# A change to a kernel

A Trainium2 kernel in raw Bass. Each change is traced through the code before it is run; then its result is given, and at the end why.

## The inputs

From the reference program:

~~~python
D_MODEL = 1024
BATCH = 1
SEQ = 256
DEPTH = 2
N_MIXERS = 2
N_RET_LAYERS = (DEPTH + 1) // 2
N_CONV_LAYERS = DEPTH // 2
RET_HEADS = D_MODEL // 256
RET_QK_DIM = D_MODEL // RET_HEADS
RET_V_DIM = 2 * D_MODEL // RET_HEADS
RET_CHUNK = 128
ROPE_BASE = 10000.0
CONV_WIDTH = 31
FF_DIM = 7 * D_MODEL // 2
N_EXPERTS = 8
TOP_K = 2
EPS = 1e-6
kernel_name = "hybrid_retention_conformer_moe"
_drawn_inputs = setup_inputs
def setup_inputs(seed: int = 0) -> dict:
    key = jax.random.key(seed)
    ks = jax.random.split(key, 20)
    f32 = jnp.float32
    D, F, E = D_MODEL, FF_DIM, N_EXPERTS
    ret_in = 2 * RET_HEADS * RET_QK_DIM + 2 * RET_HEADS * RET_V_DIM
    ret_v = RET_HEADS * RET_V_DIM
    def nrm(k, shape, fan_in):
        return jax.random.normal(k, shape, f32) * (fan_in ** -0.5)
    def gain(k, shape):
        return 1.0 + 0.02 * jax.random.normal(k, shape, f32)
    def bias(k, shape):
        return 0.02 * jax.random.normal(k, shape, f32)
    return {
        "x": jax.random.normal(ks[0], (BATCH, SEQ, D), f32),
        "positions": jnp.broadcast_to(jnp.arange(SEQ, dtype=jnp.int32)[None, :], (BATCH, SEQ)),
        "norm_mix_g": gain(ks[1], (DEPTH, D)),
        "norm_ffn_g": gain(ks[2], (DEPTH, D)),
        "final_norm_g": gain(ks[3], (D,)),
        "ret_w_in": nrm(ks[4], (N_RET_LAYERS, D, ret_in), D),
        "ret_w_out": nrm(ks[5], (N_RET_LAYERS, ret_v, D), ret_v),
        "conv_w_pw1": nrm(ks[6], (N_CONV_LAYERS, D, 2 * D), D),
        "conv_b_pw1": bias(ks[7], (N_CONV_LAYERS, 2 * D)),
        "conv_w_dw": nrm(ks[8], (N_CONV_LAYERS, CONV_WIDTH, D), CONV_WIDTH),
        "conv_b_dw": bias(ks[9], (N_CONV_LAYERS, D)),
        "conv_ln_g": gain(ks[10], (N_CONV_LAYERS, D)),
        "conv_ln_b": bias(ks[11], (N_CONV_LAYERS, D)),
        "conv_w_pw2": nrm(ks[12], (N_CONV_LAYERS, D, D), D),
        "conv_b_pw2": bias(ks[13], (N_CONV_LAYERS, D)),
        "ffn_w_gu": nrm(ks[14], (N_RET_LAYERS, D, 2 * F), D),
        "ffn_w_down": nrm(ks[15], (N_RET_LAYERS, F, D), F),
        "moe_w_router": nrm(ks[16], (N_CONV_LAYERS, D, E), D),
        "moe_w_gu": nrm(ks[17], (N_CONV_LAYERS, E, D, 2 * F), D),
        "moe_w_down": nrm(ks[18], (N_CONV_LAYERS, E, F, D), F),
    }
def setup_inputs(seed=0):
    import zlib
    import numpy as np
    out = dict(_drawn_inputs(seed))
    spreads = {}
    factors = {'final_norm_g': 9.07,
     'conv_b_pw1': 3.942,
     'conv_ln_g': 2.844,
     'conv_ln_b': 6.661,
     'conv_b_pw2': 4.827}
    for name, (base, spread) in spreads.items():
        noise = np.random.default_rng([zlib.crc32(name.encode()), seed]).standard_normal(out[name].shape)
        drawn = base * np.exp(spread * noise) if base else spread * noise
        out[name] = __import__('jax').numpy.asarray(drawn.astype(out[name].dtype))
    for name, factor in factors.items():
        out[name] = (out[name] * factor).astype(out[name].dtype)
    return out
~~~

## The kernel

This version passes the check below. Parts that the changes do not touch are left out, as marked.

~~~python
import numpy as np
import concourse.bass as bass
from concourse import mybir
from contextlib import ExitStack
SEQ, D, P = 256, 1024, 128
TILES = SEQ // P
HEADS, DQK, DV = 4, 256, 512
FF, NE = 3584, 8
TAPS = 31
EPS = 1e-6
BANK = 512
DC = D // P
RAW, SPLIT = 6, 3
BLK = 2048
STEPS = FF // BANK
STEP_BLOCKS = 6
B_OUT = 2 * (6 * D // BANK)
B_FFN = B_OUT + 2 * D // 256
B_PW1 = B_FFN + STEPS * STEP_BLOCKS
B_PW2 = B_PW1 + 8
B_MOE = B_PW2 + 4
# ... lines 22 to 24 left out
MOE_BLOCKS = STEPS * STEP_BLOCKS
# ... lines 26 to 28 left out
SOLO, MAINS, SIDE = 3, 4, 7
# ... lines 30 to 33 left out
def trunk(nc, x, positions, norm_mix_g, norm_ffn_g, final_norm_g, ret_w_in, ret_w_out, conv_w_pw1,
# ... lines 35 to 39 left out
    with ctx:
        ctx.enter_context(nc.allow_non_contiguous_dma(reason="small vectors"))
        cursor = [(nc.sbuf_base + 63) // 64 * 64]
        def at(name, shape, dt, where=None):
            size = int(np.prod(shape[1:])) * 4
            off = cursor[0] if where is None else where
            if where is None:
                cursor[0] += (size + 63) // 64 * 64
            assert off + size <= nc.sbuf_usable_end, (name, off + size)
            return nc.alloc_sbuf_tensor_at(name, shape, dt, offset=off)
        raw = [at(f"raw{i}", [P, BLK], f32) for i in range(RAW)]
        whi = [at(f"whi{i}", [P, BLK], f32r) for i in range(SPLIT)]
        wlo = [at(f"wlo{i}", [P, BLK], f32r) for i in range(SPLIT)]
# ... lines 53 to 61 left out
        ident, earlier, ones, iota, fold, share = (mats[:, i, :] for i in range(6))
# ... lines 63 to 68 left out
        rstd = at("rstd", [P, 2], f32)
        lnv = at("lnv", [P, 2, 2], f32)
# ... lines 71 to 102 left out
        conv_at = stage_at + 16384
        sig = at("sig", [P, 4, SEQ], f32, conv_at)
# ... lines 105 to 121 stand in the diff
        wr = at("wr", [P, DC, NE], f32, m_at + 20992)
        route = at("route", [P, NE * NE + 2 * NE], f32, m_at + 26048)
        perm = at("perm", [P, NE, NE], f32, m_at + 20992)
        sorted4 = at("sorted4", [P, 4, NE], f32, m_at + 21504)
        lg = at("lg", [P, TILES, NE], f32, m_at + 21504)
        srt = at("srt", [P, TILES, 8], f32, m_at + 21568)
        lgT = at("lgT", [NE, SEQ], f32, m_at + 21632)
        w64 = at("w64", [P, 2, TILES, 64], f32, m_at + 21632)
# ... lines 130 to 135 left out
        zeros = at("zeros", [P, BANK], f32r, m_at + 24000)
        z_rows = nc.dram_tensor("z_rows", (SEQ + 1, D), f32, kind="Internal").ap()
# ... lines 138 to 153 left out
        xb1 = at("xb1", [P, DC, 2 * P], f32r, z_at)
        acc = at("acc", [P, D], f32, m_at + 12288)
        side_hid = at("side_hid", [P, TILES, BANK], f32, conv_at + 4096)
        side_hT = at("side_hT", [P, 4, TILES, 2 * P], f32r, conv_at + 8192)
# ... lines 158 to 160 left out
        bank = [ctx.enter_context(nc.psum_tensor(f"bank{i}", [P, BANK], f32)) for i in range(8)]
# ... lines 162 to 167 stand in the diff
        L = {n: sem(f"ld_{n}") for n in ("x0", "x1", "pos", "gain0", "gain1", "gain2", "gain3", "gain4", "mats", "ident",
# ... lines 169 to 219 left out
        lnb_ps = sem("lnb_ps")
# ... lines 221 to 228 stand in the diff
        lg_max = sem("lg_max")
# ... lines 230 to 233 left out
        moe_set = sem("moe_set")
# ... lines 235 to 239 left out
        gather_ps = sem("gather_ps")
# ... lines 241 to 250 left out
        zn_done = sem("zn_done")
        z_stored = sem("z_stored")
# ... lines 253 to 257 left out
        onehot0_done = sem("onehot0_done")
        wr_done = sem("wr_done")
        lgT_ps = sem("lgT_ps")
# ... lines 261 to 293 left out
        def taps_to(chunk):
            return sum(c <= chunk for c, k in PE_TAPS)
# ... lines 296 to 298 left out
        SIDE_BANKS = [bank[1], bank[3]]
# ... lines 300 to 305 stand in the diff
            return eng.value_load(plan[0:1, 0, bass.ds(e, 1)], min_val=0, max_val=3)
        def wide_before(eng, e):
            return eng.value_load(plan[0:1, 1, bass.ds(e, 1)], min_val=0, max_val=4)
        block = ctx.enter_context(nc.Block())
        @block.sync
        def _(sp):
# ... lines 312 to 321 stand in the diff
                return w[bass.ds(row, 256), :].rearrange("(c p) n -> p c n", p=P)
            for n in range(12):
                for half in range(2):
                    load(2 * n + half, cols(ret_w_in[0], half, n * BANK))
                if n == 0:
                    sp.dma_start(posi[:, :], positions[0].rearrange("(t p) -> p t", p=P)).then_inc(L["pos"], 16)
                    sp.dma_start(freq[:, :], c_freq.partition_broadcast(P)).then_inc(L["freq"], 16)
                    for i, w in enumerate((conv_b_dw, conv_ln_g, conv_ln_b)):
                        sp.dma_start(small[i * DC:(i + 1) * DC, :], w[0].rearrange("(c p) -> c p", p=P)).then_inc(L["small"], 16)
                    sp.dma_start(small[3 * DC:5 * DC, :], conv_b_pw1[0].rearrange("(c p) -> c p", p=P)).then_inc(L["small"], 16)
                    sp.dma_start(small[5 * DC:6 * DC, :], norm_ffn_g[1].rearrange("(c p) -> c p", p=P)).then_inc(L["small"], 16)
# ... lines 333 to 349 left out
            for b in range(8):
                q, half = b // 2, b % 2
                sp.wait_ge(lo_done, B_PW1 + b - RAW + 1)
                slot_ = (B_PW1 + b) % RAW
                for g in range(2):
                    col = g * D + q * QUARTER
                    sp.dma_start(raw[slot_][:, :].rearrange("p (c g n) -> p c g n", c=4, g=2)[:, :, g, :],
                                 conv_w_pw1[0, half * 512:(half + 1) * 512, col:col + QUARTER]
                                 .rearrange("(c p) n -> p c n", p=P)).then_inc(arrived[slot_], 16)
            for r in range(4):
                load(B_PW2 + r, rows(conv_w_pw2[0], r * 256))
            def expert(w, e):
                return w[0, bass.ds(e, 1), :, :].rearrange("a k n -> (a k) n")
# ... lines 363 to 371 stand in the diff
            solo(0, 0)
            sp.wait_ge(order_done, 1)
            with sp.Fori(1, SOLO) as e:
                solo(expert_at(e), e)
# ... lines 376 to 414 left out
        def _(pool):
# ... lines 416 to 455 left out
            nc.gpsimd.dma_start(z_rows[SEQ:SEQ + 1, :].rearrange("o (a n) -> (o a) n", a=2),
                                zeros[0:2, :].bitcast(f32)).then_inc(table_set, 16)
# ... lines 458 to 473 left out
            def fetch(buffer, place, tile):
                return nc.gpsimd.indirect_dma_start(
                    out=xg[:, buffer, :], out_offset=None, in_=z_rows,
                    in_offset=bass.IndirectOffsetOnAxis(ap=row_of[:, place, tile:tile + 1], axis=0))
            pool.wait_ge(z_stored, 32)
            for place in range(1, SIDE):
                pool.wait_ge(ohT_ps, place)
                if place > 1:
                    pool.wait_ge(rows_in, 16 * (place - 1))
                    pool.wait_ge(rows2_in, 16 * min(place - 1, SOLO - 1))
                fetch(0, place, 0).then_inc(rows_in, 16)
# ... lines 485 to 493 stand in the diff
        def _(act):
# ... lines 495 to 499 left out
            act.dma_start(mats[:, 0, :], c_mats[:, 0, :]).then_inc(L["ident"], 16)
            act.dma_start(gains[0:1, 0, :], norm_mix_g[0:1, :]).then_inc(L["gain0"], 16)
            act.dma_start(mats[:, 1:6, :], c_mats[:, 1:6, :]).then_inc(L["mats"], 16)
            def squares(k, tiles=range(TILES)):
                for t in tiles:
# ... lines 505 to 507 left out
                    else:
# ... lines 509 to 522 stand in the diff
                        act.wait_ge(zT_done, 4 * k + 2 * t + q + 1)
                        nc.scalar.activation(xh[:, 4 * q:4 * q + 4, t, :],
                                             bank[2 * t + q][:, :].rearrange("p (c n) -> p c n", c=4),
                                             ACT.Copy).then_inc(xh_done, 1)
# ... lines 527 to 541 left out
            for n in range(1, 12):
                hi(2 * n)
                hi(2 * n + 1)
                if n == 1:
                    act.wait_ge(small_ps, 1)
                    nc.scalar.activation(smallT[:, :], bank[4][:, 256:304], ACT.Copy).then_inc(small_sb, 1)
                    nc.scalar.activation(wdwT[:, :], bank[4][:, 0:248], ACT.Copy).then_inc(small_sb, 1)
# ... lines 549 to 560 left out
            def gate(h):
                for t in range(TILES):
                    act.wait_ge(o_free, 2 * h + t + 1)
                    act.wait_ge(gr_rstd, h + 1)
                    nc.scalar.activation(o[:, h, t, :], o[:, h, t, :], ACT.Copy,
                                         scale=gr[:, 1, 2 * h + t:2 * h + t + 1]).then_inc(gated, 1)
# ... lines 567 to 610 left out
            def step(base, s, six):
                hi(base, six)
                hi(base + 1, six)
                hTh_evac(s, TILES)
                hi(base + 2, six)
                hi(base + 3, six)
                hi(base + 4, six)
                silu(s, base + 2 + 6 * six, TILES, True)
                hi(base + 5, six)
# ... lines 620 to 658 left out
            def build(m):
# ... lines 660 to 662 left out
                nc.scalar.activation(diag[:, m % 8, :], ident, ACT.Copy,
                                     scale=wdwT[:, k * DC + c:k * DC + c + 1]).then_inc(diag_done, 1)
# ... lines 665 to 685 left out
            for t in range(TILES):
                act.wait_ge(lnr_done, 1)
                nc.scalar.activation(diag[:, t, :], ident, ACT.Copy, scale=lnv[:, 1, t:t + 1]).then_inc(lnd_done, 1)
            for c in range(DC):
                act.wait_ge(yn_done, c + 1)
                own(nc.scalar.activation(y[:, c, :], y[:, c, :], ACT.Silu, bias=smallT[:, 2 * DC + c:2 * DC + c + 1],
                                         scale=smallT[:, DC + c:DC + c + 1]))
                nc.scalar.activation(xh[:, c, :, :], y[:, c, :].rearrange("p (t n) -> p t n", t=TILES), ACT.Copy).then_inc(vh_done, 1)
# ... lines 694 to 696 left out
            for t in range(TILES):
# ... lines 698 to 700 left out
                nc.scalar.activation(hT32[:, 0:4, t * P:(t + 1) * P],
                                     bank[2 * t][:, :].rearrange("p (c n) -> p c n", c=4), ACT.Copy).then_inc(hT32_done, 1)
            squares(3, (1,))
            for t in range(TILES):
                act.wait_ge(lgT_ps, t + 1)
                nc.scalar.activation(lgT[:, t * P:(t + 1) * P], bank[4 + t][0:NE, 0:P], ACT.Copy).then_inc(lgT_done, 1)
# ... lines 707 to 718 stand in the diff
                    nc.scalar.activation(xh[:, 4 * q:4 * q + 4, 0, :], banks[q][:, :].rearrange("p (c n) -> p c n", c=4),
                                         ACT.Copy).then_inc(xeh_done, 1)
            def xh_gathered2(n):
                act.wait_ge(gather2_ps, n + 1)
                for q in range(2):
                    last = nc.scalar.activation(xh[:, 4 * q:4 * q + 4, 1, :],
                                                bank[2 + q][:, :].rearrange("p (c n) -> p c n", c=4), ACT.Copy)
                last.then_inc(xeh2_done, 1)
            def ohT_evac(e, tiles):
                act.wait_ge(ohT_ps, e + 1)
                nc.scalar.activation(onehotT[:, 0:tiles, :],
                                     bank[6][:, 0:tiles * SEQ].rearrange("p (s n) -> p s n", s=tiles),
                                     ACT.Copy).then_inc(ohT_done, 1)
            def y_hi(used):
                act.wait_ge(pe_done, used)
                for n in range(2):
                    nc.scalar.activation(yh[:, 0, n * BANK:(n + 1) * BANK], DOWN[0][n][:, :], ACT.Copy).then_inc(yh_done, 1)
            def y_hi2(used):
                act.wait_ge(pe_done, used)
                for n in range(2):
                    last = nc.scalar.activation(yh[:, 1, n * BANK:(n + 1) * BANK], DOWN[1][n][:, :], ACT.Copy)
# ... lines 740 to 757 stand in the diff
                    hi(B_MOE + 8, six + i)
                    silu(done + 1 + i, B_MOE + 6 + 6 * (six + i), tiles)
# ... lines 760 to 765 stand in the diff
                act.wait_ge(hid_done, 2 * s)
                act.wait_ge(hT_ps, 2 * s)
                nc.scalar.activation(gate_in, bank[0][:, :], ACT.Copy).then_inc(silu_done, 1)
            def up_out(before):
                act.wait_ge(pe_done, before)
                nc.scalar.activation(up_in, bank[2][:, :], ACT.Copy).then_inc(hid_done, 1)
# ... lines 772 to 775 left out
            def hidT_hi(s):
                act.wait_ge(hid_done, 2 * s)
# ... lines 778 to 784 stand in the diff
                gate_out(done, B_MOE + 2 + 6 * six)
                hi(B_MOE + 4, six)
                hi(B_MOE + 5, six)
# ... lines 788 to 794 stand in the diff
                    hi(B_MOE + 8, six + i)
                    gate_out(done + 1 + i, B_MOE + 6 + 6 * (six + i))
                    hi(B_MOE + 9, six + i)
                    hi(B_MOE + 10, six + i)
# ... lines 799 to 804 stand in the diff
                nc.scalar.activation(side_hid[:, 1, :], SIDE_BANKS[1][:, :], ACT.Copy).then_inc(gate1_out, 1)
# ... lines 806 to 868 left out
            def side_y_hi():
                act.wait_ge(side_done, 1)
                act.wait_ge(tile1_free, 2 * MAINS)
                for n in range(2):
                    nc.scalar.activation(yh[:, 0, n * BANK:(n + 1) * BANK], SIDE_DOWN[0][n][:, :], ACT.Copy).then_inc(yh_done, 1)
                nc.scalar.activation(yh[:, 1, :], acc[:, :], ACT.Copy).then_inc(side_yh_done, 1)
            def last_round(kind):
# ... lines 876 to 880 left out
                with act.Fori(1, 3) as j:
                    plain_step(s + 4 + j, kind, six + j)
                hidden_hi(s + STEPS, kind)
            def main_onehotT_out(i):
# ... lines 885 to 899 stand in the diff
                with act.Else():
# ... lines 901 to 905 left out
                hi(B_MOE + MOE_BLOCKS, STEPS * e)
                xh_gathered(e + 1)
# ... lines 908 to 913 stand in the diff
            with act.If(need_of(act, SOLO) < 1):
# ... lines 915 to 924 left out
            nc.scalar.activation(onehotT[:, 0, :], bank[5][:, 0:SEQ], ACT.Copy).then_inc(ohT_done, 1)
            act.wait_ge(side_ohT_ps, 1)
            nc.scalar.activation(side_onehotT[:, :, :], bank[4][:, :].rearrange("p (s n) -> p s n", s=2),
                                 ACT.Copy).then_inc(side_ohT_done, 1)
            act.wait_ge(side_gather_ps, 1)
            for q in range(4):
                for t, xb in enumerate((xb0, xb1)):
                    nc.scalar.activation(xb[:, 2 * q:2 * q + 2, 0:P], SIDE_ROWS[q][:, :, t, :],
                                         ACT.Copy).then_inc(side_xh_done, 1)
# ... lines 934 to 956 left out
            y_hi(B_MOE + MOE_BLOCKS * NE)
            squares(4)
        @block.vector
        def _(dve):
            seq = [0]
            def own(ins):
                seq[0] += 1
# ... lines 964 to 971 stand in the diff
                nc.vector.tensor_scalar(ms[:, t:t + 1], ss[:, t:t + 1], 1.0 / D, EPS, ALU.mult, ALU.add).then_inc(ms_done, 1)
            def normalise(k, t, halves=(0, 1)):
                dve.wait_ge(L[f"gain{k}"], 16)
                dve.wait_ge(rstd_done, 2 * k + t + 1)
                for h in halves:
                    cols = slice(h * BANK, (h + 1) * BANK)
                    nc.vector.scalar_tensor_tensor(z[:, t, cols], res[:, t, cols], rstd[:, t:t + 1],
# ... lines 979 to 985 left out
            def xl_evac(k, tiles=range(TILES)):
                for t in tiles:
                    for q in range(2):
                        dve.wait_ge(xh_done, 4 * k + 2 * t + q + 1)
                        nc.vector.tensor_tensor(xl[:, 4 * q:4 * q + 4, t, :],
                                                bank[2 * t + q][:, :].rearrange("p (c n) -> p c n", c=4),
                                                xh[:, 4 * q:4 * q + 4, t, :].bitcast(f32),
                                                ALU.subtract).then_inc(xl_done, 1)
# ... lines 994 to 1029 left out
            def rope(n):
# ... lines 1031 to 1033 left out
                for t in range(TILES):
                    src = bank[2 * (n % 3) + t][:, :].rearrange("p (a d) -> p a d", a=4)
# ... lines 1036 to 1162 left out
            def step(base, s, six):
                lo(base, six)
                lo(base + 1, six)
                hTl_evac(s, TILES)
                for b in range(2, 6):
                    lo(base + b, six)
                hidden_scaled(s, base + 4 + 6 * six)
# ... lines 1170 to 1201 left out
            count = [0]
# ... lines 1203 to 1298 left out
            before = route[:, 0:64].rearrange("p (a b) -> p a b", a=NE)
# ... lines 1300 to 1327 left out
            dve.wait_ge(moe_set, 5)
            for t in range(TILES):
                place = rk[:, 5, t, :]
# ... lines 1331 to 1333 left out
                last = nc.vector.tensor_tensor(slot[:, 0:NE, 2 * t + 1, 1], place, planf[:, 4, :], ALU.add)
            own(last)
            def first_onehot(tile):
                for h in range(2):
                    for t in range(TILES):
                        at_ = tile * P + h * HALF
                        last = nc.vector.tensor_scalar(onehot[:, t, at_:at_ + HALF], iota[:, h * HALF:(h + 1) * HALF],
# ... lines 1341 to 1350 stand in the diff
            nc.vector.tensor_copy(rk[:, 6, 1, :], iota[:, 0:NE])
            own(nc.vector.tensor_tensor(planf[:, 5, :], count, route[:, 64:64 + NE], ALU.add))
            own(nc.vector.tensor_tensor(planf[:, 0, 0:1], planf[:, 0, 0:1], planf[:, 1, 0:1], ALU.add))
            nc.vector.tensor_tensor(plan[:, 0, 1:2], planf[:, 0, 0:1], planf[:, 2, 0:1], ALU.add).then_inc(plan_done, 1)
            def xl_gathered(e, banks=bank):
                for q in range(2):
                    dve.wait_ge(xeh_done, 2 * e + q + 1)
                    nc.vector.tensor_tensor(xl[:, 4 * q:4 * q + 4, 0, :], banks[q][:, :].rearrange("p (c n) -> p c n", c=4),
                                                   xh[:, 4 * q:4 * q + 4, 0, :].bitcast(f32), ALU.subtract).then_inc(xel_done, 1)
# ... lines 1360 to 1378 left out
            def later_slots():
# ... lines 1380 to 1386 left out
                for t in range(TILES):
                    place = sorted4[:, t, 1:NE]
# ... lines 1389 to 1410 left out
            def xl_gathered2(n):
                dve.wait_ge(xeh2_done, n + 1)
                for q in range(2):
                    last = nc.vector.tensor_tensor(xl[:, 4 * q:4 * q + 4, 1, :],
                                                   bank[2 + q][:, :].rearrange("p (c n) -> p c n", c=4),
                                                   xh[:, 4 * q:4 * q + 4, 1, :].bitcast(f32), ALU.subtract)
                last.then_inc(xel2_done, 1)
            def y_lo(e):
                for n in range(2):
                    dve.wait_ge(yh_done, 2 * e + n + 1)
                    cols = slice(n * BANK, (n + 1) * BANK)
                    nc.vector.tensor_tensor(yl[:, 0, cols], DOWN[0][n][:, :], yh[:, 0, cols].bitcast(f32),
                                            ALU.subtract).then_inc(yl_done, 1)
            def y_lo2(n2):
                dve.wait_ge(y2h_done, n2 + 1)
                for n in range(2):
                    cols = slice(n * BANK, (n + 1) * BANK)
                    last = nc.vector.tensor_tensor(yl[:, 1, cols], DOWN[1][n][:, :], yh[:, 1, cols].bitcast(f32), ALU.subtract)
                last.then_inc(y2l_done, 1)
            def accumulate(e, banks=SCAT, share_at=None, halves=(0, 1)):
                for n in halves:
                    dve.wait_ge(scat_ps, 2 * e + n + 1)
                    for t in range(TILES):
                        cols = slice(n * BANK, (n + 1) * BANK)
                        last = nc.vector.scalar_tensor_tensor(res[:, t, cols], banks[2 * t + n][:, :],
# ... lines 1436 to 1439 left out
                            last.then_inc(res_done, 1)
# ... lines 1441 to 1464 stand in the diff
                dve.wait_ge(silu_done, 2 * s + 2)
                nc.vector.tensor_tensor(hidT, bank[2][:, 0:2 * P].rearrange("p (c n) -> p c n", c=4), gateT,
                                        ALU.mult).then_inc(hid_done, 1)
            def hidT_lo(s):
                dve.wait_ge(hTh_done, s)
                nc.vector.tensor_tensor(hT[:, :, 0, P:P + HALF], hidT, hT[:, :, 0, HALF:P].bitcast(f32),
# ... lines 1471 to 1477 stand in the diff
                    accumulate(e)
# ... lines 1479 to 1485 stand in the diff
                    lo(B_MOE + 8, six + i)
                    lo(B_MOE + 9, six + i)
# ... lines 1488 to 1493 stand in the diff
                    hidT_lo(s)
# ... lines 1495 to 1559 left out
            def side_y_lo():
                for n in range(2):
                    dve.wait_ge(yh_done, 2 * SIDE + n + 1)
                    cols = slice(n * BANK, (n + 1) * BANK)
                    nc.vector.tensor_tensor(yl[:, 0, cols], SIDE_DOWN[0][n][:, :], yh[:, 0, cols].bitcast(f32),
                                            ALU.subtract).then_inc(yl_done, 1)
                dve.wait_ge(side_yh_done, 1)
                nc.vector.tensor_tensor(yl[:, 1, :], acc[:, :], yh[:, 1, :].bitcast(f32), ALU.subtract).then_inc(side_yl_done, 1)
# ... lines 1568 to 1596 left out
            later_plan()
            lo(B_MOE + 3)
# ... lines 1599 to 1605 stand in the diff
                with dve.Else():
                    with dve.If(need > 1):
# ... lines 1608 to 1610 left out
                lo(B_MOE + MOE_BLOCKS, STEPS * e)
# ... lines 1612 to 1618 stand in the diff
            accumulate(SOLO)
# ... lines 1620 to 1662 left out
        def _(pe):
# ... lines 1664 to 1874 left out
            def chunk_turn(t, kind, banks=bank[2:4], of=hid):
                for c in range(4):
                    dst, src = banks[t][:, c * P:(c + 1) * P], of[:, t, c * P:(c + 1) * P]
# ... lines 1878 to 1912 left out
            def step(base, s, first=False, six=0):
                pe.wait_ge(silu_done, 2 * s)
                columns(base, bank[0:2], 0, six=six)
                columns(base + 1, bank[0:2], 1, six=six)
                pe.wait_ge(hTl_done, s)
                columns(base + 2, bank[2:4], 0, six=six)
                columns(base + 3, bank[2:4], 1, six=six)
                rows(base + 4, hTh, hTl, 0, first, False, six)
                rows(base + 5, hTh, hTl, 2, False, False, six)
                hT_turn(s)
# ... lines 1923 to 2027 left out
            for t in range(TILES):
# ... lines 2029 to 2033 left out
                last.then_inc(lgT_ps, 1)
# ... lines 2035 to 2038 left out
            def keep_busy(products):
                for _ in range(products):
                    nc.tensor.matmul(bank[7][:, :], zeros[:, 0:P], zeros[:, :], start=True, stop=True)
            pe.wait_ge(moe_set, 5)
            keep_busy(6)
            pe.wait_ge(sel_done, 1)
            nc.tensor.matmul(bank[5][:, 0:3 * NE], earlier,
                             rk[:, 4:6, :, :].rearrange("p i t e -> p (i t e)")[:, 0:3 * NE], start=True, stop=False)
# ... lines 2047 to 2076 stand in the diff
                                               ident)
                    if c == 3 and halfway is not None:
                        last.then_inc(halfway, 1)
                return last
            def side_gather():
                pe.wait_ge(side_rows_in, 32)
                for c in range(DC):
# ... lines 2084 to 2093 left out
            def scatter(e, tiles, banks=SCAT, back=onehotT, halves=(0, 1)):
                for n in halves:
                    cols = slice(n * BANK, (n + 1) * BANK)
                    pe.wait_ge(yl_done, 2 * e + n + 1)
                    for t in range(TILES):
                        for s in range(tiles):
                            dst, where = banks[2 * t + n][:, :], back[:, s, t * P:(t + 1) * P]
# ... lines 2101 to 2103 left out
            def scatter_before(e):
                with pe.If(need_before(pe, e) > 1):
                    pe.wait_ge(y2l_done, wide_before(pe, e))
# ... lines 2107 to 2127 left out
            def expert(e, need):
# ... lines 2129 to 2139 left out
                with pe.If(need > 1):
                    pe.wait_ge(xel2_done, wide_before(pe, e) + 1)
# ... lines 2142 to 2173 left out
                turn_rows(0, bank[0:2], gather_ps).then_inc(gather_ps, 1)
# ... lines 2175 to 2182 stand in the diff
                need = need_of(pe, e)
                opening_gates(e, need)
                expert(e, need)
            def main_columns(base, dst, half, need, six):
                pe.wait_ge(hi_done, base + 1 + 6 * six)
# ... lines 2188 to 2198 left out
            def main_rows(base, first_chunk, stop, need, six):
                pe.wait_ge(hi_done, base + 1 + 6 * six)
# ... lines 2201 to 2346 left out
def constants():
# ... lines 2348 to 2366 left out
    first = np.where(e == 0, 1000, 0)
# ... lines 2368 to 2386 left out
~~~

## The check

Each version is built for the chip and then run in the instruction-level simulator with its race detector on. The run must end, and the outputs must be finite and agree with the reference within bounds. A version can fail by a data race, a semaphore race, a deadlock, NaN or inf, wrong values, a read of memory that it has not written, or a refusal by the build. The simulator fills memory that was never written with NaN and refuses most reads of bytes that still belong to an earlier tile.

## Change 1, to the kernel above

~~~diff
--- before.py
+++ after.py
@@ -105,17 +105,18 @@
         y = at("y", [P, DC, SEQ], f32, z_at)
         sq = at("sq", [P, DC, SEQ], f32, conv_at + 8192)
         unread = at("unread", [P, TILES, D], f32, conv_at + 16384)
-        unread3 = at("unread3", [P, TILES, D], f32, conv_at + 8192)
+        unread3 = at("unread3", [P, TILES, D], f32, conv_at)
         uT = at("uT", [P, DC, PAD + SEQ], f32, conv_at + 16384)
         bias2 = at("bias2", [P, D], f32, conv_at + 16384 + 9152 + 8192)
-        warm = at("warm", [P, 2], f32, conv_at + 16384 + 9152 + 12288)
+        warm = lnv[:, 0, :]
         diag = at("diag", [P, 8, P], f32, stage_at + 8192)
-        zh = at("zh", [P, TILES, D], f32r, conv_at)
-        zl = at("zl", [P, TILES, D], f32r, conv_at + 8192)
         hT32 = at("hT32", [P, DC, SEQ], f32, conv_at + 16384)
         m_at = conv_at + 24576
         yh = at("yh", [P, 2, D], f32r, m_at)
         yl = at("yl", [P, 2, D], f32r, m_at + 8192)
+        spare = [at("spare0", [P, BLK], f32, m_at), at("spare1", [P, BLK], f32, conv_at + 8192),
+                 at("spare2", [P, BLK], f32, m_at + 8192), at("spare3", [P, BLK], f32, conv_at + 16384)]
+        ring = raw + spare
         onehot = at("onehot", [P, TILES, 2 * P], f32r, m_at + 16384)
         onehotT = at("onehotT", [P, 2, SEQ], f32r, m_at + 18432)
         identr = at("identr", [P, P], f32r, m_at + 20480)
@@ -162,6 +163,7 @@
         def sem(name):
             return ctx.enter_context(nc.semaphore(name))
         arrived = [sem(f"arrived{i}") for i in range(RAW)]
+        spare_in = [sem(f"spare_in{i}") for i in range(len(spare))]
         hi_done = sem("hi_done")
         lo_done = sem("lo_done")
         pe_done = sem("pe_done")
@@ -221,8 +223,7 @@
         yn_done = sem("yn_done")
         vh_done = sem("vh_done")
         vl_done = sem("vl_done")
-        zh_done = sem("zh_done")
-        zl_done = sem("zl_done")
+        identr_done = sem("identr_done")
         hT32_done = sem("hT32_done")
         hT32b_done = sem("hT32b_done")
         lg_ps = sem("lg_ps")
@@ -300,6 +301,26 @@
         SIDE_DOWN = [[bank[6], bank[7]], [bank[1], bank[3]]]
         SCAT_SIDE = [bank[6], bank[7], bank[1], bank[3]]
         SIDE_ROWS = [b[:, :].rearrange("p (c t n) -> p c t n", c=2, t=2) for b in SCAT_SIDE]
+        FIRST_RING = [(B_MOE + i) % RAW for i in range(RAW)] + [RAW + i for i in range(len(spare))]
+        def home(block, six=0):
+            turn_of = block - B_MOE
+            if not isinstance(six, int) or not 0 <= turn_of < MOE_BLOCKS:
+                return block % RAW
+            return FIRST_RING[turn_of % (len(ring) if turn_of < MOE_BLOCKS - RAW else MOE_BLOCKS - RAW)]
+        def user_before(block):
+            return max((b for b in range(block) if home(b) == home(block)), default=-1)
+        def landings(block, six=0):
+            place = home(block, six)
+            if isinstance(six, int) and block < B_MOE + MOE_BLOCKS:
+                in_turn = sum(home(b) == place for b in range(block + 1))
+            else:
+                in_turn = block // RAW + 1
+                in_turn -= sum(b % RAW == place for b in range(B_MOE, B_MOE + MOE_BLOCKS))
+                in_turn += sum(home(b) == place for b in range(B_MOE, B_MOE + MOE_BLOCKS))
+            return in_turn + sum(home(b) == place for b in range(B_PW1, B_PW2))
+        landed_in = arrived + spare_in
+        def absolute(block, six):
+            return (block + 6 * six, 0) if isinstance(six, int) else (block, six)
         def need_of(eng, e):
             return eng.value_load(plan[0:1, 0, bass.ds(e + 1, 1)], min_val=0, max_val=3)
         def need_before(eng, e):
@@ -312,10 +333,19 @@
             for t in range(TILES):
                 sp.dma_start(res[:, t, :], x[0, t * P:(t + 1) * P, :]).then_inc(L[f"x{t}"], 16)
             def load(base, src, six=0):
-                if base >= RAW:
-                    sp.wait_ge(lo_done, base - RAW + 1 + 6 * six)
-                dst = raw[base % RAW][:, :].rearrange("p (c n) -> p c n", c=src.shape[1])
-                sp.dma_start(dst, src).then_inc(arrived[base % RAW], 16)
+                base, six = absolute(base, six)
+                place = home(base, six)
+                before = user_before(base) if isinstance(six, int) and base < B_MOE + MOE_BLOCKS else base - RAW
+                if before >= 0:
+                    sp.wait_ge(lo_done, before + 1 + 6 * six)
+                elif place == RAW:
+                    sp.wait_ge(lnb_ps, 1)
+                elif place == RAW + 2:
+                    sp.wait_ge(lo_done, B_MOE + 1)
+                elif place == RAW + 3:
+                    sp.wait_ge(lgT_ps, TILES)
+                dst = ring[place][:, :].rearrange("p (c n) -> p c n", c=src.shape[1])
+                sp.dma_start(dst, src).then_inc(landed_in[place], 16)
             def cols(w, half, col):
                 return w[half * 512:(half + 1) * 512, bass.ds(col, BANK)].rearrange("(c p) n -> p c n", p=P)
             def rows(w, row):
@@ -363,9 +393,15 @@
             def solo(x, e):
                 wg, wd = expert(moe_w_gu, x), expert(moe_w_down, x)
                 gu(wg, B_MOE, 0, STEPS * e)
-                with sp.Fori(0, STEPS - 1) as i:
+                def step(i):
                     gu(wg, B_MOE + 4, i + 1, STEPS * e + i)
                     down(wd, B_MOE + 8, i, STEPS * e + i)
+                if isinstance(e, int):
+                    for i in range(STEPS - 1):
+                        step(i)
+                else:
+                    with sp.Fori(0, STEPS - 1) as i:
+                        step(i)
                 down(wd, B_MOE + 40, STEPS - 1, STEPS * e)
             def expert_at(place):
                 return sp.value_load(plan[0:1, 2, bass.ds(place, 1)], min_val=0, max_val=NE - 1)
@@ -485,9 +521,10 @@
                 if place < SOLO:
                     fetch(1, place, 1).then_inc(rows2_in, 16)
                 build_onehot(onehot, place).then_inc(onehot_done, 1)
-                if place == 1:
+                if place == 2:
                     for t in range(2):
                         fetch(2 + t, SIDE, t).then_inc(side_rows_in, 16)
+                if place == 1:
                     build_onehot(side_onehot, SIDE).then_inc(side_onehot_done, 1)
             root(4)
         @block.scalar
@@ -509,14 +546,13 @@
                         act.wait_ge(res_done, 2 * (k - 1 if k < 4 else k - 1 + NE) + t + 1)
                     dst = unread[:, t, :] if k == 1 else unread3[:, t, :] if k == 3 else z[:, t, :]
                     nc.scalar.activation(dst, res[:, t, :], ACT.Square, accum_out=ss[:, t:t + 1]).then_inc(ss_done, 1)
-            def transfers(base):
-                split_in_two = sum(b <= base and b % RAW == base % RAW for b in range(B_PW1, B_PW2))
-                return base // RAW + 1 + split_in_two
             def hi(base, six=0):
-                act.wait_ge(arrived[base % RAW], 16 * transfers(base) + 16 * six)
+                base, six = absolute(base, six)
+                place = home(base, six)
+                act.wait_ge(landed_in[place], 16 * landings(base, six) + 16 * six)
                 if base >= SPLIT:
                     act.wait_ge(pe_done, base - SPLIT + 1 + 6 * six)
-                nc.scalar.activation(whi[base % SPLIT][:, :], raw[base % RAW][:, :], ACT.Copy).then_inc(hi_done, 1)
+                nc.scalar.activation(whi[base % SPLIT][:, :], ring[place][:, :], ACT.Copy).then_inc(hi_done, 1)
             def xh_evac(k, tiles=range(TILES)):
                 for t in tiles:
                     for q in range(2):
@@ -707,12 +743,15 @@
             for t in range(TILES):
                 act.wait_ge(z_done, 12 + 2 * t + 2)
                 act.wait_ge(rstd_done, 6 + t + 1)
-                nc.scalar.activation(zh[:, t, :], z[:, t, :], ACT.Copy, scale=rstd[:, t:t + 1]).then_inc(zh_done, 1)
-            nc.scalar.activation(identr[:, :], ident, ACT.Copy).then_inc(zh_done, 1)
+                nc.scalar.activation(z[:, t, :], z[:, t, :], ACT.Copy, scale=rstd[:, t:t + 1]).then_inc(zn_done, 1)
             hi(B_MOE + 2)
+            nc.scalar.activation(identr[:, :], ident, ACT.Copy).then_inc(identr_done, 1)
             act.wait_ge(lg_max, 1)
             nc.scalar.activation(rk[:, 0, :, :], rk[:, 7, :, :], ACT.Exp).then_inc(ex_done, 1)
             nc.scalar.activation(warm[:, 0:1], smallT[:, 0:1], ACT.Silu)
+            act.wait_ge(zn_done, 2)
+            for t in range(TILES):
+                act.dma_start(z_rows[t * P:(t + 1) * P, :], z[:, t, :]).then_inc(z_stored, 16)
             def xh_gathered(e, banks=bank):
                 for q in range(2):
                     act.wait_ge(gather_ps, 2 * e + q + 1)
@@ -740,18 +779,19 @@
                 last.then_inc(y2h_done, 1)
             def expert(e, tiles):
                 six, done = STEPS * e, STEPS * e + STEPS
-                with act.If(e > 0):
+                later = not isinstance(e, int)
+                if later:
                     y_hi(B_MOE + 6 * six)
                 if tiles == 2:
-                    xh_gathered2(wide_before(act, e))
-                with act.If(e > 0):
+                    xh_gathered2(wide_before(act, e) if later else 0)
+                if later:
                     hi(B_MOE + 2, six)
                     hi(B_MOE + 3, six)
                 silu(done, B_MOE + 2 + 6 * six, tiles)
                 hi(B_MOE + 4, six)
                 hi(B_MOE + 5, six)
                 ohT_evac(e, tiles)
-                with act.Fori(0, STEPS - 1) as i:
+                def step(i):
                     hTh_evac(done + 1 + i, tiles)
                     hi(B_MOE + 6, six + i)
                     hi(B_MOE + 7, six + i)
@@ -760,6 +800,12 @@
                     hi(B_MOE + 9, six + i)
                     hi(B_MOE + 10, six + i)
                     hi(B_MOE + 11, six + i)
+                if later:
+                    with act.Fori(0, STEPS - 1) as i:
+                        step(i)
+                else:
+                    for i in range(STEPS - 1):
+                        step(i)
                 hTh_evac(done + STEPS, tiles)
             def gate_out(s, before):
                 act.wait_ge(pe_done, before)
@@ -778,7 +824,8 @@
                 nc.scalar.activation(hT[:, :, 0, HALF:P], hidT, ACT.Copy).then_inc(hTh_done, 1)
             def expert_few(e):
                 six, done = STEPS * e, STEPS * e + STEPS
-                with act.If(e > 0):
+                later = not isinstance(e, int)
+                if later:
                     y_hi(B_MOE + 6 * six)
                     hi(B_MOE + 2, six)
                     hi(B_MOE + 3, six)
@@ -788,7 +835,7 @@
                 up_out(B_MOE + 4 + 6 * six)
                 gate_silu(done)
                 ohT_evac(e, 1)
-                with act.Fori(0, STEPS - 1) as i:
+                def step(i):
                     hi(B_MOE + 6, six + i)
                     hidT_hi(done + 1 + i)
                     hi(B_MOE + 7, six + i)
@@ -799,6 +846,12 @@
                     up_out(B_MOE + 8 + 6 * (six + i))
                     gate_silu(done + 1 + i)
                     hi(B_MOE + 11, six + i)
+                if later:
+                    with act.Fori(0, STEPS - 1) as i:
+                        step(i)
+                else:
+                    for i in range(STEPS - 1):
+                        step(i)
                 hidT_hi(done + STEPS)
             def side_gates_out(before):
                 act.wait_ge(pe_done, before)
@@ -885,15 +938,9 @@
                 act.wait_ge(ohT_ps, i + SOLO + 1)
                 nc.scalar.activation(onehotT[:, 0, :], bank[3][:, 0:SEQ], ACT.Copy).then_inc(ohT_done, 1)
             xh_gathered(0)
-            act.wait_ge(zl_done, 2)
-            for t in range(TILES):
-                nc.scalar.activation(z[:, t, :], z[:, t, :], ACT.Copy, scale=rstd[:, t:t + 1]).then_inc(zn_done, 1)
-            act.wait_ge(zn_done, 2)
-            for t in range(TILES):
-                act.dma_start(z_rows[t * P:(t + 1) * P, :], z[:, t, :]).then_inc(z_stored, 16)
             act.wait_ge(plan_done, 1)
             hi(B_MOE + 3)
-            with act.Fori(0, SOLO) as e:
+            def solo(e):
                 need = need_of(act, e)
                 with act.If(need < 1):
                     expert_few(e)
@@ -908,6 +955,9 @@
                 hi(B_MOE + MOE_BLOCKS + 1, STEPS * e)
                 with act.If(need > 1):
                     y_hi2(B_MOE + MOE_BLOCKS + 6 * STEPS * e)
+            solo(0)
+            with act.Fori(1, SOLO) as e:
+                solo(e)
             y_hi(B_MAIN)
             hi(B_MAIN + 2)
             hi(B_MAIN + 3)
@@ -964,8 +1014,9 @@
                 ins.then_inc(dve_seq, 1)
                 dve.wait_ge(dve_seq, seq[0])
             def lo(base, six=0):
+                base, six = absolute(base, six)
                 dve.wait_ge(hi_done, base + 1 + 6 * six)
-                nc.vector.tensor_tensor(wlo[base % SPLIT][:, :], raw[base % RAW][:, :],
+                nc.vector.tensor_tensor(wlo[base % SPLIT][:, :], ring[home(base, six)][:, :],
                                         whi[base % SPLIT][:, :].bitcast(f32), ALU.subtract).then_inc(lo_done, 1)
             def mean_square(k, t):
                 dve.wait_ge(ss_done, 2 * k + t + 1)
@@ -1341,10 +1392,6 @@
                                                        slot[:, 0, 2 * t + tile, h:h + 1], None, ALU.is_equal)
                 return last
             first_onehot(0).then_inc(onehot0_done, 1)
-            for t in range(TILES):
-                dve.wait_ge(zh_done, t + 1)
-                nc.vector.scalar_tensor_tensor(zl[:, t, :], z[:, t, :], rstd[:, t:t + 1], zh[:, t, :].bitcast(f32),
-                                               ALU.mult, ALU.subtract).then_inc(zl_done, 1)
             first_onehot(1).then_inc(onehot_done, 1)
             count = bank[5][:, 2 * NE:3 * NE]
             nc.vector.tensor_copy(rk[:, 6, 0, :], count)
@@ -1441,24 +1488,31 @@
                 return last
             def expert(e, tiles):
                 six, done = STEPS * e, STEPS * e + STEPS
-                with dve.If(e > 0):
+                later = not isinstance(e, int)
+                if later:
                     y_lo(e)
                 if tiles == 2:
-                    xl_gathered2(wide_before(dve, e))
-                with dve.If(e > 0):
+                    xl_gathered2(wide_before(dve, e) if later else 0)
+                if later:
                     lo(B_MOE + 2, six)
                     lo(B_MOE + 3, six)
                     accumulate(e)
                 hidden(done, B_MOE + 4 + 6 * six, tiles)
                 lo(B_MOE + 4, six)
                 lo(B_MOE + 5, six)
-                with dve.Fori(0, STEPS - 1) as i:
+                def step(i):
                     hTl_evac(done + 1 + i, tiles)
                     for b in range(6, 10):
                         lo(B_MOE + b, six + i)
                     hidden(done + 1 + i, B_MOE + 8 + 6 * (six + i), tiles)
                     lo(B_MOE + 10, six + i)
                     lo(B_MOE + 11, six + i)
+                if later:
+                    with dve.Fori(0, STEPS - 1) as i:
+                        step(i)
+                else:
+                    for i in range(STEPS - 1):
+                        step(i)
                 hTl_evac(done + STEPS, tiles)
             def hidT_product(s):
                 dve.wait_ge(hT_ps, 2 * s + 2)
@@ -1471,7 +1525,8 @@
                                         ALU.subtract).then_inc(hTl_done, 1)
             def expert_few(e):
                 six, done = STEPS * e, STEPS * e + STEPS
-                with dve.If(e > 0):
+                later = not isinstance(e, int)
+                if later:
                     y_lo(e)
                     lo(B_MOE + 2, six)
                     lo(B_MOE + 3, six)
@@ -1479,7 +1534,7 @@
                 lo(B_MOE + 4, six)
                 hidT_product(done)
                 lo(B_MOE + 5, six)
-                with dve.Fori(0, STEPS - 1) as i:
+                def step(i):
                     lo(B_MOE + 6, six + i)
                     hidT_lo(done + 1 + i)
                     lo(B_MOE + 7, six + i)
@@ -1488,6 +1543,12 @@
                     lo(B_MOE + 10, six + i)
                     hidT_product(done + 1 + i)
                     lo(B_MOE + 11, six + i)
+                if later:
+                    with dve.Fori(0, STEPS - 1) as i:
+                        step(i)
+                else:
+                    for i in range(STEPS - 1):
+                        step(i)
                 hidT_lo(done + STEPS)
             def hidden_lo(s, kind):
                 if kind == FEW:
@@ -1599,7 +1660,7 @@
             shares()
             row_addresses()
             dve.wait_ge(plan_done, 1)
-            with dve.Fori(0, SOLO) as e:
+            def solo(e):
                 need = need_of(dve, e)
                 with dve.If(need < 1):
                     expert_few(e)
@@ -1612,7 +1673,10 @@
                 xl_gathered(e + 1)
                 lo(B_MOE + MOE_BLOCKS + 1, STEPS * e)
                 with dve.If(need > 1):
-                    y_lo2(wide_before(dve, e))
+                    y_lo2(wide_before(dve, e) if not isinstance(e, int) else 0)
+            solo(0)
+            with dve.Fori(1, SOLO) as e:
+                solo(e)
             y_lo(SOLO)
             lo(B_MAIN + 2)
             lo(B_MAIN + 3)
@@ -2047,30 +2111,16 @@
             nc.tensor.matmul(bank[5][:, NE:3 * NE], ones, rk[:, 6, :, :].rearrange("p t e -> p (t e)"),
                              start=False, stop=True).then_inc(rank_ps, 1)
             keep_busy(4)
-            def gather(tile, banks=None, rows_of=onehot, halfway=None):
+            def gather(tile, halfway=None):
                 for c in range(DC):
-                    dst = (banks or bank[2 * tile:2 * tile + 2])[c // 4][:, c % 4 * P:(c % 4 + 1) * P]
+                    dst = bank[2 * tile + c // 4][:, c % 4 * P:(c % 4 + 1) * P]
                     for t in range(TILES):
-                        where = rows_of[:, t, tile * P:(tile + 1) * P]
-                        nc.tensor.matmul(dst, zh[:, t, c * P:(c + 1) * P], where, start=t == 0, stop=False)
-                        last = nc.tensor.matmul(dst, zl[:, t, c * P:(c + 1) * P], where, start=False, stop=t == TILES - 1)
+                        last = nc.tensor.matmul(dst, z[:, t, c * P:(c + 1) * P],
+                                                onehot[:, t, tile * P:(tile + 1) * P].bitcast(f32),
+                                                start=t == 0, stop=t == TILES - 1)
                     if c == 3 and halfway is not None:
                         last.then_inc(halfway, 1)
                 return last
-            def first_gather():
-                pe.wait_ge(moe_set, 5)
-                for n in range(2):
-                    nc.tensor.matmul(bank[n][:, :], zeros[:, 0:P], zeros[:, :], start=True, stop=False)
-                pe.wait_ge(onehot0_done, 1)
-                for part, final in ((zh, False), (zl, True)):
-                    if final:
-                        pe.wait_ge(zl_done, 2)
-                    for c in range(DC):
-                        for t in range(TILES):
-                            last = nc.tensor.matmul(bank[c // 4][:, c % 4 * P:(c % 4 + 1) * P], part[:, t, c * P:(c + 1) * P],
-                                                    onehot[:, t, 0:P], start=False, stop=final and c % 4 == 3 and t == TILES - 1)
-                        if final and c % 4 == 3:
-                            last.then_inc(gather_ps, 1)
             def turn_rows(buffer, banks, halfway=None):
                 for c in range(DC):
                     last = nc.tensor.transpose(banks[c // 4][:, c % 4 * P:(c % 4 + 1) * P], xg[:, buffer, c * P:(c + 1) * P],
@@ -2175,8 +2225,10 @@
                 pe.wait_ge(hTl_done, done + STEPS)
                 expert_rows(B_MOE + 40, 0, False, need, six)
                 expert_rows(B_MOE + 41, 2, True, need, six)
-            pe.wait_ge(zh_done, 3)
-            first_gather()
+            pe.wait_ge(zn_done, TILES)
+            pe.wait_ge(onehot0_done, 1)
+            gather(0, gather_ps).then_inc(gather_ps, 1)
+            pe.wait_ge(identr_done, 1)
             pe.wait_ge(plan_done, 1)
             pe.wait_ge(moe_set, 5)
             with pe.Fori(0, SOLO) as e:
~~~

### Trace

1. The diff, in order:
- Buffers: `unread3` moves to conv_at, `warm` becomes `lnv[:, 0, :]`, and `zh`/`zl` go. `spare0..3` ([P, 2048] f32, 8192 bytes each) lie at m_at, conv_at+8192, m_at+8192 and conv_at+16384; `ring = raw + spare`.
- Semaphores: `spare_in` and `identr_done` are added; `zh_done` and `zl_done` go.
- Helpers: `home`, `user_before`, `landings` and `absolute` map a block to a ring place and an arrival count.
- Sync: `load` uses the helpers; `solo` unrolls for an int expert.
- Gpsimd: the side row fetch moves to place 2.
- Scalar: `hi` uses `landings` in place of `transfers`; z is scaled in place and stored to `z_rows` earlier; `expert` and `expert_few` branch on `later` in Python, and `solo` is called for 0 and then in `act.Fori(1, SOLO)`.
- Vector: `lo` reads `ring[home(...)]`; the `zl` loop goes; the same unrolling is done.
- Tensor: `gather` multiplies fp32 z by `onehot`; `first_gather` goes.

2. Block constants. B_OUT = 2*12 = 24, B_FFN = 24+8 = 32, B_PW1 = 32+42 = 74, B_PW2 = 82, B_MOE = 86, MOE_BLOCKS = 42. `FIRST_RING` is [2,3,4,5,0,1,6,7,8,9], as 86 % 6 = 2. Turns 0 to 35 cycle through ten places; turns 36 to 41 take `turn_of % 36` = 0..5, so places 2,3,4,5,0,1. Block 122 has 122 % 6 = 2, and block 128 also gives 2, so the return to a six-place ring is aligned. Closed by `turn_of < MOE_BLOCKS - RAW`.

3. Reuse in the ring. Does a load overwrite an unread block? `user_before(96)` (turn 10, place 2) is 86, giving `lo_done` >= 87. `user_before(122)` is 116 (turn 30), giving 117. `user_before(86)` is 80, as before. `lo` is the second reader, after `hi`, since it waits `hi_done`. The printed waits cover reuse.

4. First use of the spares. Place 6 waits `lnb_ps`, place 7 comes after it on the same queue, place 8 waits `lo_done` >= 87, and place 9 waits `lgT_ps` >= 2. Place 9 overlays `hT32`, and `lgT_ps` comes with the router products per tile. Place 7 overlays `sq`, conv_at+8192 to conv_at+16384; `unread3` now ends at conv_at+8192, so it does not meet place 7. The readers of `sq` and `bias2` are on left-out lines, so no finding is set down there.

5. Arrival counts. The old code was `split_in_two = sum(b <= base and b % RAW == base % RAW for b in range(B_PW1, B_PW2))`. It adds one extra landing for each PW1 block already reached, because such a block is loaded by two DMAs (`for g in range(2)`, each `then_inc(arrived[slot_], 16)`). The new return is `in_turn + sum(home(b) == place for b in range(B_PW1, B_PW2))`. The test `b <= base` has gone. Does `in_turn` make up for it?

6. Blocks 74..81 have homes 2,3,4,5,0,1,2,3. The added sum is therefore 2 for places 2 and 3, and 1 for places 0, 1, 4 and 5, whatever `block` is. For an int `six` and a block below 128, `in_turn = sum(home(b) == place for b in range(block + 1))`, an exact count of blocks with no subtraction. So nothing compensates on this branch.

7. First trips. The printed loop `for n in range(1, 12): hi(2 * n)` starts with `hi(2)`. `absolute(2, 0)` is (2, 0), and `home(2)` is 2 because turn_of = -84 is outside the range. `in_turn` = 1, the sum = 2, so `landings` = 3. The wait is `arrived[2]` >= 48, where the old code waited for 16. Block 2 is one `dma_start` with one increment of 16. The next load into place 2 is block 8, whose `user_before(8)` = 2 gives `sp.wait_ge(lo_done, 3)`. `lo(2)` waits `hi_done` >= 3, which `hi(2)` has to supply. Sync waits on vector, vector on scalar, scalar on sync.

8. Could another increment of `arrived[2]` let it through? The preceding version waits for exactly 16 there and 32 at block 8; an extra increment would have made those waits meet too early. The only other printed increments are the PW1 ones, which come after block 68's load on the same sync queue and require `lo_done` >= 69. The cycle stands. By the same rule a call of `hi(0)` would need 16*(1+1) = 32, with block 6 held behind `lo_done` >= 1, so the stop may come even earlier. The DMA page of the Trainium skill says a finished DMA yields its full 16, so one landing cannot reach 48.

9. Middle and last values on the same branch. At block 80, place 2: blocks 2,8,...,80 make 14, plus 2, giving 16; the real landings are 14 plus the two extras, 16. From there on the formula is right: block 86 gives 15+2 = 17. Blocks of the first expert on spares count from 1, because no PW1 block has a spare home. The formula is correct late and wrong for the early int-indexed blocks.

10. The register branch. It computes `block // RAW + 1`, takes off 7 blocks per place for the first expert and adds the real number. Each raw place gets turns k, k+10, k+20, k+30 and one of the last six, 5 in all, so the change is -2. For block 130 (place 4) this is 22 - 2 + 1 = 21: 15 earlier blocks (4,10,...,82 are 14, and block 130 itself), 5 from the first expert and 1 extra. It agrees. If an FFN loop used a register `six`, its counts would be too low by 1 on places with one split block; those lines are left out.

11. The fp32 gather. `z` is f32 and `onehot` is bitcast to f32, so both operands agree. Each group of 128 columns finishes its two products before the next group's start flag; the PSUM page says that flag clears bits and leaves data, so the completed groups survive. The scaling of z is ordered by `pe.wait_ge(zn_done, TILES)`.

12. Stores and fetches. Scalar waits `zn_done` >= 2 and then issues two DMAs of 16 on `z_stored`; gpsimd waits 32 before `fetch`. The side fetch at place 2 remains after that wait. `identr_done` is incremented once and waited for once. The removed `zh_done`/`zl_done` waits have no printed leftover.

13. `warm` on `lnv[:, 0, :]`: the printed write follows the layer norm on scalar, whose diag reads use `lnv[:, 1, ...]`. Other uses are not printed; nothing to conclude.

14. Weighing. The late ring arithmetic and the gather hold on the printed lines. The unconditional split count makes an early `hi` wait for bytes whose load waits for that same `hi`; it is met in the first projection, before any MoE code, on every schedule, and no wrong data is needed to reach it. The forecast is a deadlock at block 2 or earlier.

Verdict before the run: it deadlocks (chance of passing: 3 in 100).

### Result

The version deadlocked.

~~~text
DeadlockException: Deadlock detected!
simulate(): machine quiescent with 24 timeline(s) still parked — deadlock:
  core 0 I-1232: parked on SemWait { wait: SyncWait { sync_type: semaphore, id: 151, ant_name: Some("gr_var"), wait_mode: sem_ge_imm, wait_value: Some(1), wait_reg: None }, receive_overhead_ns: 35 }
  core 0 I-1416: parked on SemWait { wait: SyncWait { sync_type: semaphore, id: 100, ant_name: Some("arrived0"), wait_mode: sem_ge_imm, wait_value: Some(32), wait_reg: None }, receive_overhead_ns: 8 }
[cut]
~~~

## Trying a fix

Step 7 found this: the `arrived0` wait for 32 matches its `hi(0)`, since `landings(0)` is 1+1. The `gr_var` line likely follows; the rest is cut. The split sum needs `b <= block`. Step 10's FFN register branch then also needs its minus 2 confined to MoE blocks.

~~~diff
--- before.py
+++ after.py
@@ -316,7 +316,8 @@
             else:
                 in_turn = block // RAW + 1
-                in_turn -= sum(b % RAW == place for b in range(B_MOE, B_MOE + MOE_BLOCKS))
-                in_turn += sum(home(b) == place for b in range(B_MOE, B_MOE + MOE_BLOCKS))
-            return in_turn + sum(home(b) == place for b in range(B_PW1, B_PW2))
+                if block >= B_MOE:
+                    in_turn -= sum(b % RAW == place for b in range(B_MOE, B_MOE + MOE_BLOCKS))
+                    in_turn += sum(home(b) == place for b in range(B_MOE, B_MOE + MOE_BLOCKS))
+            return in_turn + sum(b <= block and home(b) == place for b in range(B_PW1, B_PW2))
         landed_in = arrived + spare_in
         def absolute(block, six):
~~~

Block 0 now waits for 16 and block 2 for 16. Block 80 keeps 16 landings and block 128 keeps 22-2+2 = 22. A register FFN block before 74 gets only its own count, as before the change. The MoE counts do not move. The remaining risk is a second fault in the spare buffers, whose earlier users at `m_at` and `conv_at` are partly left out, or in `warm`. The printed waits look sound, so passing is more likely than not. Chance of passing: 77 in 100.

The patched version passed the check.

The run confirms that the early waits can be met; it was made in the simulator, not on a chip. The patch cures the fault and gives up no part of the change. Its `if block >= B_MOE` guards an FFN loop assumed from left-out lines, and was not run apart from `b <= block`. The cause says "Step 7" and "its `hi(0)`"; step 7 works `hi(2)`, and step 8 has `hi(0)`.

## Why change 1 failed

The rule is plain counting in the code, with the DMA page's completion increment of 16: a wait may count only landings whose loads are issued without waiting for it. Before the change, `b <= base` in `transfers` kept the second DMA of each pw1 block out of every earlier block's count. A chip would hang as well, since on the printed lines every later load into place 0 is held behind a `lo_done` count that `hi(0)` must first let through (not run).

The trace in hindsight. The forecast was right. Steps 5 to 8 decided it: the dropped `b <= base`, the sum that applies "whatever `block` is", and the closed wait among sync, scalar and vector. The message shows the stop at block 0, the earlier place that step 8 allowed for.

Step 10's second fault, counts too low by 1 on some places if an FFN loop uses a register `six`, rested on left-out lines. With the split sum cut at `block` they would be too low by 2 on each raw place; the patched version rules this out through `if block >= B_MOE`. Steps 4 and 13 left `sq`, `bias2` and `warm` open for unprinted readers. The deadlock settles neither, but the patched version keeps those placements and passed, so the simulator met no fault there.

To carry over. When a semaphore count is rewritten for a buffer ring, evaluate it for the first block of each place and around each change of the pattern. Check that it counts every landing up to that block, and none whose load waits, directly or through other engines, for that same wait.
